# A change to a kernel

A Trainium2 kernel in raw Bass. Each change is traced through the code before it is run; then its result is given, and at the end why.

## The inputs

From the reference program:

~~~python
D_MODEL = 4096
BATCH = 1
SEQ = 256
DEPTH = 1
CHUNK = 64
Q_BLOCK = 128
HEAD_DIM = 128
ATTN_WIDTH = D_MODEL // 2
ATTN_HEADS = ATTN_WIDTH // HEAD_DIM
RNN_WIDTH = D_MODEL // 2
RNN_BLOCKS = 16
RNN_BLOCK_DIM = RNN_WIDTH // RNN_BLOCKS
CONV_W = 4
RG_C = 8.0
N_BRANCH = 2
EPS = 1e-6
IN_SPLITS = (ATTN_WIDTH, ATTN_WIDTH, ATTN_WIDTH, ATTN_WIDTH, ATTN_HEADS, RNN_WIDTH, RNN_WIDTH)
IN_COLS = sum(IN_SPLITS)
kernel_name = "hybrid_fox_rglru_gated_merge"
_drawn_inputs = setup_inputs
def setup_inputs(seed: int = 0) -> dict:
    key = jax.random.key(seed)
    ks = jax.random.split(key, 24)
    D = D_MODEL
    f32 = jnp.float32
    nrm = lambda k, shape, s: jax.random.normal(k, shape, f32) * s
    x = nrm(ks[0], (BATCH, SEQ, D), 1.0)
    c = nrm(ks[1], (BATCH, D), 1.0)
    w_ada = nrm(ks[2], (D, 3 * D), 0.5 * D ** -0.5)
    b_ada = nrm(ks[3], (3 * D,), 0.02)
    norm_w = 1.0 + nrm(ks[4], (D,), 0.02)
    w_in = nrm(ks[5], (D, IN_COLS), D ** -0.5)
    b_f = 3.0 + nrm(ks[6], (ATTN_HEADS,), 0.5)
    q_norm_w = 1.0 + nrm(ks[7], (HEAD_DIM,), 0.02)
    k_norm_w = 1.0 + nrm(ks[8], (HEAD_DIM,), 0.02)
    conv_w = nrm(ks[9], (CONV_W, RNN_WIDTH), CONV_W ** -0.5)
    conv_b = nrm(ks[10], (RNN_WIDTH,), 0.02)
    w_rg_a = nrm(ks[11], (RNN_BLOCKS, RNN_BLOCK_DIM, RNN_BLOCK_DIM), RNN_BLOCK_DIM ** -0.5)
    b_rg_a = nrm(ks[12], (RNN_WIDTH,), 0.02)
    w_rg_x = nrm(ks[13], (RNN_BLOCKS, RNN_BLOCK_DIM, RNN_BLOCK_DIM), RNN_BLOCK_DIM ** -0.5)
    b_rg_x = nrm(ks[14], (RNN_WIDTH,), 0.02)
    a_base = jax.random.uniform(ks[15], (RNN_WIDTH,), f32, 0.9, 0.999)
    sig_l = a_base ** (1.0 / RG_C)
    lru_lambda = jnp.log(sig_l) - jnp.log1p(-sig_l)
    w_br_attn = nrm(ks[16], (ATTN_WIDTH, D), ATTN_WIDTH ** -0.5)
    w_br_rnn = nrm(ks[17], (RNN_WIDTH, D), RNN_WIDTH ** -0.5)
    w_gate = nrm(ks[18], (D, N_BRANCH * D), D ** -0.5)
    b_gate = nrm(ks[19], (N_BRANCH * D,), 0.02)
    w_out = nrm(ks[20], (D, D), D ** -0.5)
    return {"x": x, "c": c, "w_ada": w_ada, "b_ada": b_ada, "norm_w": norm_w,
            "w_in": w_in, "b_f": b_f, "q_norm_w": q_norm_w, "k_norm_w": k_norm_w,
            "conv_w": conv_w, "conv_b": conv_b, "w_rg_a": w_rg_a, "b_rg_a": b_rg_a,
            "w_rg_x": w_rg_x, "b_rg_x": b_rg_x, "lru_lambda": lru_lambda,
            "w_br_attn": w_br_attn, "w_br_rnn": w_br_rnn, "w_gate": w_gate,
            "b_gate": b_gate, "w_out": w_out}
def setup_inputs(seed=0):
    import zlib
    import numpy as np
    out = dict(_drawn_inputs(seed))
    spreads = {}
    factors = {'b_ada': 3.884,
     'norm_w': 8.0,
     'b_f': 6.715,
     'q_norm_w': 8.0,
     'k_norm_w': 8.0,
     'conv_b': 6.569,
     'w_rg_a': 2.871,
     'b_rg_a': 64.0,
     'b_rg_x': 41.322,
     'b_gate': 21.846}
    for name, (base, spread) in spreads.items():
        noise = np.random.default_rng([zlib.crc32(name.encode()), seed]).standard_normal(out[name].shape)
        drawn = base * np.exp(spread * noise) if base else spread * noise
        out[name] = __import__('jax').numpy.asarray(drawn.astype(out[name].dtype))
    for name, factor in factors.items():
        out[name] = (out[name] * factor).astype(out[name].dtype)
    return out
~~~

## The kernel

This version passes the check below. Parts that the changes do not touch are left out, as marked.

~~~python
from contextlib import ExitStack
import concourse.bass as bass
from concourse import mybir
F32 = mybir.dt.float32
F32R = mybir.dt.float32r
ALU = mybir.AluOpType
ACT = mybir.ActivationFunctionType
AX = mybir.AxisListType
P = 128
D = 4096
SEQ = 256
NT = SEQ // P
KT = D // P
HEADS = 16
WIDTH = HEADS * P
BLOCKS = WIDTH // P
TAPS = 4
EPS = 1e-6
CW = 512
UK = 2
BPJ = CW // P
LAND = 4
PARTS = 2
ACCS = 2
CH = D // CW
GU = D // (UK * P)
RU = WIDTH // (UK * P)
XR_COL = 4 * WIDTH + HEADS
K_BLK, V_BLK, ZA_BLK, XR_BLK, ZR_BLK = 16, 32, 48, 64, 80
GROUPS = 8
ADA_T = D // P
KPG = KT // GROUPS
FIRST_SLOTS = 16
FIRST_ACC = 3
# ... lines 35 to 74 left out
for place, job in enumerate(ENDING):
    kind, blk0, col0 = KINDS[place // 4]
    COLUMNS[job] = (kind, place % 4, blk0 + place % 4 * BPJ, col0 + place % 4 * CW)
JOBS = []
UNITS = []
# ... lines 80 to 86 left out
for cc in range(CH):
    add_job("ga", cc, GU, 0)
    add_job("ba", cc, RU, 0)
N_R = len(UNITS)
for cc in range(CH):
    add_job("gr", cc, GU, 0)
    add_job("br", cc, RU, 0)
N_O = len(UNITS)
for cc in range(CH):
    add_job("out", cc, GU, 0)
N_ALL = len(UNITS)
# ... lines 98 to 103 left out
    if kind == "w" and index[1]:
        by_act += 1
        FREED.append(("act", by_act))
    else:
        by_dve += 1
        FREED.append(("dve", by_dve))
FINAL = {}
for j, (kind, index, *_) in enumerate(JOBS):
    if kind == "w" and index[2]:
        FINAL[COLUMNS[index[0]][:2]] = j
def is_silu(j):
    kind, index, *_ = JOBS[j]
    return kind == "w" and index[2] and COLUMNS[index[0]][0] in ("za", "zr")
EMPTY_AT, SILU_AT = {}, {}
for j in range(len(JOBS)):
    if FREED[j][0] == "dve":
        EMPTY_AT.setdefault(last_unit(j) + 2, []).append(j)
    if is_silu(j):
        SILU_AT[last_unit(j) + 4] = j
N_F = group_last(GROUPS - 1) + READY + 1
STATS_AT, n_stats, stat_u = {}, 0, 0
for what, blk0 in (("q", 0), ("k", K_BLK)):
    for i in range(4):
        stat_u = max(stat_u, last_unit(FINAL[what, i]) + 3)
        for b in range(BPJ):
            for t in range(NT):
                if len(STATS_AT.get(stat_u, [])) == 3:
                    stat_u += 1
                STATS_AT.setdefault(stat_u, []).append((FINAL[what, i], blk0 + i * BPJ + b, t))
N_RQK = stat_u + 1
N_HEAD = max(N_RQK + 4, last_unit(FINAL["v", 3]) + 3)
HEAD_STEPS = ("turn", "score", "probs", "value", "y")
PE_ORDER = ("score", "value", "y", "probs", "turn")
ACT_ORDER = ("turn", "probs", "score", "y")
DVE_ORDER = ("score", "probs", "value", "y")
HEADS_AT = {}
for h in range(HEADS):
    for i, step in enumerate(HEAD_STEPS):
        HEADS_AT.setdefault(N_HEAD + (h + i) * 5 // 2, {})[step] = h
N_HEADS_END = max(HEADS_AT)
FROW_AT = {}
for h in range(HEADS):
    FROW_AT.setdefault(N_F + 26 if h < 2 else N_HEAD + (h - 1) * 5 // 2 + 4, []).append(h)
assert N_HEADS_END + 2 <= N_A + GU
RG_EVERY = 10
RSUM_AT = [N_R + (q + 1) * 2 * (GU + RU) for q in range(CH // 2)]
RG_START = [N_HEADS_END + 3 + RG_EVERY * n for n in range(BLOCKS)]
assert RG_START[-1] + RG_EVERY + 10 <= N_R + 5
MT_AT = {N_O - RU + 1 + 2 * k: k for k in range(CH)}
RES_AT = {}
for q in range(CH // 2):
    for t in range(RES_TILES):
        RES_AT[N_R + q * 2 * (GU + RU) + 5 + t * 5 // 4] = (q, t)
class Steps:
    def __init__(self, eng, sem):
        self.eng, self.sem, self.n = eng, sem, 0
        self.last = None
    def did(self, instruction, sem=None, value=None):
        if sem is None:
            self.n += 1
            instruction.then_inc(self.sem, 1)
            self.last = (self.sem, self.n)
        else:
            instruction.then_inc(sem, 1)
            self.last = (sem, value)
    def sync(self):
        if self.last is not None:
            self.eng.wait_ge(*self.last)
def build(nc, x, c, w_ada, b_ada, norm_w, w_in, b_f, q_norm_w, k_norm_w, conv_w, conv_b,
          w_rg_a, b_rg_a, w_rg_x, b_rg_x, lru_lambda, w_br_attn, w_br_rnn, w_gate, b_gate,
          w_out, y):
    ctx = ExitStack()
    with ctx:
        top = [(nc.sbuf_base + 31) // 32 * 32]
        def region(nbytes):
            at = top[0]
            top[0] += (nbytes + 31) // 32 * 32
            assert top[0] <= nc.sbuf_usable_end
            return at
        def at(name, shape, dt, offset):
            return nc.alloc_sbuf_tensor_at(name, shape, dt, offset=offset)
# ... lines 185 to 195 left out
        acc = at("acc", [P, GROUPS, 2, CW], F32, r_hi)
        acc_lo = at("acc_lo", [P, GROUPS, 2, CW], F32R, r_hi)
# ... lines 198 to 202 left out
        ada_first = at("ada_first", [P, FIRST_SLOTS, 2, CW], F32, blk(32))
        ya_hi = at("ya_hi", [P, HEADS, NT, P], F32R, blk(0))
        ya_lo = at("ya_lo", [P, HEADS, NT, P], F32R, blk(K_BLK))
        yr_hi = at("yr_hi", [P, BLOCKS, NT, P], F32R, blk(XR_BLK))
        yr_lo = at("yr_lo", [P, BLOCKS, NT, P], F32R, blk(ZR_BLK))
        merged = at("merged", [P, CH, NT, CW], F32, blk(V_BLK))
        res_gate = at("res_gate", [P, CH, CW], F32, blk(0))
        res_land = at("res_land", [P, RES_SLOTS, 2 * CW], F32, blk(K_BLK))
        x_out = at("x_out", [P, 2, NT, CW], F32, blk(XR_BLK))
        land = at("land", [P, LAND, UK, CW], F32, r_land)
        w_hi = at("w_hi", [P, PARTS, UK, CW], F32R, r_whi)
        w_lo = at("w_lo", [P, PARTS, UK, CW], F32R, r_wlo)
# ... lines 215 to 225 left out
        sp = at("sp", [P, 2, BLOCKS], F32, region(128))
        spt = at("spt", [P, 6, BLOCKS], F32, region(384))
# ... lines 228 to 235 left out
        ada_ring = at("ada_ring", [P, RING, 2, CW], F32, r_scr)
        acc_hi = {g: at(f"acc_hi{g}", [P, 2, CW], F32R, r_hi + (g + 2) * 4 * K if g + 2 < GROUPS else r_scr + 8 * K)
# ... lines 238 to 251 left out
        gate = at("gate", [P, NT, CW], F32, r_scr)
# ... lines 253 to 259 left out
        racc = at("racc", [P, 2 * CW], F32, r_scr + 4 * K)
        racc_lo = at("racc_lo", [P, 2 * CW], F32R, r_scr + 4 * K)
        racc_hi = at("racc_hi", [P, 2 * CW], F32R, r_scr + 8 * K)
        otmp = at("otmp", [P, NT, CW], F32, r_scr)
        ps_acc = psum("ps_acc", [P, ACCS, NT, CW])
# ... lines 265 to 276 left out
        turned_bank = lambda i: ps_acc[:, i // NT % ACCS, i % NT].rearrange("p (k t d) -> p k t d", k=2, t=NT)
# ... lines 278 to 282 left out
        split_done, unit_done = sem("split_done"), sem("unit_done")
        acc_free, acc_copied = sem("acc_free"), sem("acc_copied")
        ada_used, ada_by_pe, dve_step = sem("ada_used"), sem("ada_by_pe"), sem("dve_step")
# ... lines 286 to 320 left out
        ot_rdy, out_rdy = sem("ot_rdy"), sem("out_rdy")
        stored = [sem(f"stored{i}") for i in range(2)]
# ... lines 323 to 328 left out
        y_v = y.rearrange("b (t p) n -> p (b t) n", p=P)
        def weights(n):
# ... lines 331 to 334 left out
            col += COLUMNS[index[0]][3] if kind == "w" else index * CW
            return src[:, k * UK:(k + 1) * UK, col:col + CW]
# ... lines 337 to 364 left out
        def _(sp_):
            def load(n):
                if n >= LAND:
                    sp_.wait_ge(split_done, n - LAND + 1)
                sp_.dma_start(land[:, n % LAND], weights(n)).then_inc(landed[n % LAND], 16)
            def load_ada(a):
                src = ada_v[:, a % ADA_T, 0:2, a // ADA_T * CW:(a // ADA_T + 1) * CW]
                if a < ADA_T:
                    if a - FIRST_SLOTS in FIRST_BY_PE:
                        sp_.wait_ge(ada_by_pe, FIRST_BY_PE.index(a - FIRST_SLOTS) + 1)
                    elif a >= FIRST_SLOTS:
                        sp_.wait_ge(ada_used, ada_done(a - FIRST_SLOTS))
                    sp_.dma_start(ada_first[:, a % FIRST_SLOTS], src).then_inc(ada_first_in[a % FIRST_SLOTS], 16)
                else:
                    b = a - ADA_T
                    if b >= RING:
                        sp_.wait_ge(ada_used, ada_done(a - RING))
                    sp_.dma_start(ada_ring[:, b % RING], src).then_inc(ada_in[b % RING], 16)
            sp_.dma_start(cvec[:], c.rearrange("b (p t) -> (b p) t", t=ADA_T)).then_inc(c_in, 16)
            for t in range(NT):
                sp_.dma_start(x_full[:, t, :], x_v[:, t, :]).then_inc(x_in[t], 16)
# ... lines 386 to 392 left out
            for n in range(N_ALL):
# ... lines 394 to 396 left out
                if n == N_F:
                    sp_.wait_ge(ada_used, ada_done(GROUPS * ADA_T - 1))
                    sp_.dma_start(wf[:], w_in_v[:, :, 4 * WIDTH:XR_COL]).then_inc(wf_in, 16)
                if n == N_F + 22:
                    sp_.wait_ge(f_sum, 1)
                    sp_.dma_start(f_dram, ff[:]).then_inc(f_kept, 16)
                for h in FROW_AT.get(n, []):
                    if h >= 2:
                        sp_.wait_ge(fh_rdy, (h - 1) * 3)
                    else:
                        sp_.wait_ge(f_kept, 16)
                    sp_.dma_start(f_row[:, h % 2], f_dram[h:h + 1, :].to_broadcast([P, SEQ])).then_inc(f_row_in[h % 2], 16)
                for b in range(BLOCKS):
                    if n == RG_START[b] + 6:
                        if b == 0:
                            sp_.wait_ge(scored, HEADS)
                        else:
                            sp_.wait_ge(rg_done, b)
                        sp_.dma_start(wrg[:, 0], w_rg_a[b]).then_inc(wrg_in, 16)
                        sp_.dma_start(wrg[:, 1], w_rg_x[b]).then_inc(wrg_in, 16)
                if N_A <= n < N_O:
                    g, u = divmod(n - N_A, GU + RU)
                    if u == (GU if g == 0 else 6):
                        if g == 0:
                            sp_.wait_ge(scored, HEADS)
                        elif g <= CH:
                            sp_.wait_ge(acc_free, FREED[N_W_JOBS + 2 * g - 1][1])
                        else:
                            sp_.wait_ge(gate_used, g - CH)
                        for t in range(NT):
                            sp_.dma_start(gate[:, t], b_gate_v[:, g * CW:(g + 1) * CW].to_broadcast([P, CW])
                                          ).then_inc(bias_in, 16)
                if n == N_R + 4:
                    sp_.wait_ge(unit_done, N_R)
                if n in RES_AT:
                    q, t = RES_AT[n]
                    i = q * RES_TILES + t
                    if i >= RES_SLOTS:
                        sp_.wait_ge(res_used, i - RES_SLOTS + 1)
                    sp_.dma_start(res_land[:, i % RES_SLOTS], ada_v[:, t, 2, q * 2 * CW:(q + 1) * 2 * CW]
                                  ).then_inc(res_in[i % RES_SLOTS], 16)
                if N_R <= n < N_O and (n - N_R) % (2 * (GU + RU)) == 8:
                    q = (n - N_R) // (2 * (GU + RU))
                    sp_.dma_start(res_gate[:, 2 * q:2 * q + 2].rearrange("p a n -> p (a n)"),
                                  b_ada_v[:, 2 * D + q * 2 * CW:2 * D + (q + 1) * 2 * CW]
                                  .to_broadcast([P, 2 * CW])).then_inc(rbias_in, 16)
                if n >= N_O:
                    cc, u = divmod(n - N_O, GU)
                    if cc == 0 and u == 6:
                        sp_.wait_ge(unit_done, N_O)
                    if u == 8:
                        if cc >= 2:
                            sp_.wait_ge(stored[cc % 2], cc // 2 * 16)
                        sp_.dma_start(x_out[:, cc % 2], x_v[:, :, cc * CW:(cc + 1) * CW]
                                      ).then_inc(xo_in[cc % 2], 16)
                    if u == 10 and cc >= 1:
                        sp_.wait_ge(out_rdy, cc)
                        sp_.dma_start(y_v[:, :, (cc - 1) * CW:cc * CW], x_out[:, (cc - 1) % 2]
                                      ).then_inc(stored[(cc - 1) % 2], 16)
            for t in range(NT):
                sp_.wait_ge(out_rdy, CH + t)
                sp_.dma_start(y_v[:, t, (CH - 1) * CW:], x_out[:, 1, t]).then_inc(stored[1], 16)
            sp_.wait_ge(stored[0], 16 * CH // 2)
            sp_.wait_ge(stored[1], 16 * CH // 2 + 16)
        @block.scalar
        def _(act):
            def hi(n):
                act.wait_ge(landed[n % LAND], n // LAND * 16 + 16)
                if n >= PARTS:
                    act.wait_ge(hi_used, n - PARTS + 1)
                    act.wait_ge(split_done, n - PARTS + 1)
                act.activation(w_hi[:, n % PARTS], land[:, n % LAND], ACT.Copy).then_inc(hi_rdy, 1)
            def scale_x(i):
                for t in range(NT):
                    part = x_full[:, t, i * 1024:(i + 1) * 1024]
                    act.activation(part, part, ACT.Copy, scale=rstd[:, t:t + 1]).then_inc(xs_rdy, 1)
            def take_xt(i):
                act.wait_ge(xt_t, i + 1)
                act.activation(xt[:, 2 * i:2 * i + 2], turned_bank(i), ACT.Copy).then_inc(xt_rdy, 1)
            def round_sums(g):
                if g == GROUPS - 1:
                    act.wait_ge(ada_used, ada_done(GROUPS * ADA_T - 1))
                else:
                    act.wait_ge(ada_used, ada_done((g + 1) * ADA_T - 1))
                act.activation(acc_hi[g][:], acc[:, g], ACT.Copy).then_inc(sums_hi, 1)
            def mod_tiles(g, kks):
                act.wait_ge(modc_rdy, g)
                if g == 1:
                    act.wait_ge(xt_rdy, KT // 2)
                for kk in kks:
                    part = xt[:, g * KPG + kk].rearrange("p t d -> p (t d)")
                    act.activation(part, part, ACT.Identity, bias=modc[:, 0, kk:kk + 1], scale=modc[:, 1, kk:kk + 1]
                                   ).then_inc(mod_rdy, 1)
            def round_h(g):
                act.wait_ge(mod_rdy, g * KPG)
                part = slice(g * KPG, (g + 1) * KPG)
                act.activation(h_hi[:, part], xt[:, part], ACT.Copy).then_inc(h_rnd, 1)
# ... lines 494 to 496 left out
            def mod_first(k):
                part = xt[:, k].rearrange("p t d -> p (t d)")
                act.activation(part, part, ACT.Identity, bias=modc[:, 0, k:k + 1], scale=modc[:, 1, k:k + 1]
# ... lines 500 to 540 left out
            def head_step(step, h):
                if step == "turn":
# ... lines 543 to 549 left out
                if step == "score":
# ... lines 551 to 557 left out
                if step == "probs":
# ... lines 559 to 594 left out
            for n in range(PARTS, N_ALL):
                hi(n)
                j = UNITS[n - PARTS][0]
                if n - PARTS == last_unit(j) and FREED[j][0] == "act":
                    act.wait_ge(unit_done, n - PARTS + 1)
                    b0 = COLUMNS[JOBS[j][1][0]][2]
                    act.activation(store[:, b0:b0 + BPJ].rearrange("p b t d -> p t b d"),
                                   ps_acc[:, j % ACCS].rearrange("p t (b d) -> p t b d", d=P), ACT.Copy
# ... lines 603 to 635 left out
                if n - 1 in EMPTY_AT:
                    for j in EMPTY_AT[n - 1]:
                        if is_silu(j):
# ... lines 639 to 641 left out
                            act.activation(store[:, b0:b0 + BPJ].rearrange("p b t d -> p t b d"),
                                           ps_acc[:, j % ACCS].rearrange("p t (b d) -> p t b d", d=P),
                                           ACT.Sigmoid).then_inc(z_sig, 1)
                for step in ACT_ORDER:
                    if step in HEADS_AT.get(n - 2, {}):
                        head_step(step, HEADS_AT[n - 2][step])
                for b in range(BLOCKS):
# ... lines 649 to 663 left out
        def _(dve):
            st = Steps(dve, dve_step)
            def lo(n):
                dve.wait_ge(hi_rdy, n + 1)
                if n >= PARTS:
                    dve.wait_ge(unit_done, n - PARTS + 1)
                dve.tensor_tensor(w_lo[:, n % PARTS], land[:, n % LAND], w_hi[:, n % PARTS].bitcast(F32),
                                  ALU.subtract).then_inc(split_done, 1)
            def ada(a):
# ... lines 673 to 681 left out
                if a == ADA_T - 1:
                    dve.wait_ge(ada_used, ada_done(a) - 2)
                    for part in (slice(0, CW // 2), slice(CW // 2, CW)):
                        sums = acc[:, FIRST_ACC, :, part]
                        dve.scalar_tensor_tensor(sums, ada_first[:, t % FIRST_SLOTS, :, part], cvec[:, t:t + 1], sums,
                                                 ALU.mult, ALU.add).then_inc(ada_used, 1)
                    return
                if t == 0:
                    ins = dve.tensor_scalar(flat, src, cvec[:, 0:1], None, ALU.mult)
                else:
                    dve.wait_ge(ada_used, ada_done(a) - 1)
                    ins = dve.scalar_tensor_tensor(flat, src, cvec[:, t:t + 1], flat, ALU.mult, ALU.add)
                ins.then_inc(ada_used, 1)
            def mod_columns(k0, k1, bank, sums, *signal):
# ... lines 696 to 699 left out
                dve.wait_ge(colsum, sums)
                part = slice(k0 % KPG, k0 % KPG + k1 - k0)
                bias = cols[:, 0:2 * KT].rearrange("p (s k) -> p s k", s=2)
                if k0 // KPG in WIDE:
                    turned_sums = acc[:, k0 // KPG]
                    for i, rows in enumerate((ps_c, ps_d)):
                        st.did(dve.transpose(turned_sums[:, i], rows[:]))
                    st.sync()
                    for q in range(P // 32):
                        own = slice(q * 32, q * 32 + 32)
                        found = turned_sums[own].rearrange("p s (k b) -> p s k b", k=KPG)[:, :, :, q * 32]
                        st.did(dve.tensor_tensor(modc[own, :, part], found, bias[own, :, k0:k1], ALU.add))
                else:
                    st.did(dve.tensor_tensor(modc[:, :, part], found, bias[:, :, k0:k1], ALU.add))
                st.sync()
                st.did(dve.scalar_tensor_tensor(modc[:, 1, part], modc[:, 1, part], 1.0,
                                                cols[:, 2 * KT + k0:2 * KT + k1], ALU.add, ALU.mult), *signal)
            def mod_tile(k):
                part = xt[:, k].rearrange("p t d -> p (t d)")
                kk = k % KPG
                return dve.tensor_scalar(part, part, modc[:, 1, kk:kk + 1], modc[:, 0, kk:kk + 1], ALU.mult, ALU.add)
# ... lines 721 to 736 left out
            def log1p_ratio(t):
                st.did(dve.tensor_scalar(t(2), t(1), 2.0, None, ALU.add))
                st.sync()
                st.did(dve.reciprocal(t(2), t(2)))
            def log1p_square(t):
                st.sync()
                st.did(dve.tensor_tensor(t(3), t(1), t(2), ALU.mult))
                st.sync()
                st.did(dve.tensor_tensor(t(4), t(3), t(3), ALU.mult))
                st.sync()
                st.did(dve.tensor_scalar(t(2), t(4), 1.0 / (2 * LOG1P_TERMS + 1), None, ALU.mult))
            def log1p_terms(t, top, low):
                for k in range(top, low - 1, -1):
                    st.sync()
                    st.did(dve.scalar_tensor_tensor(t(2), t(2), 1.0 / (2 * k + 1), t(4), ALU.add, ALU.mult))
            def log1p_end(t):
                st.sync()
                st.did(dve.scalar_tensor_tensor(t(2), t(2), 1.0, t(3), ALU.add, ALU.mult))
            dve.wait_ge(c_in, 16)
            dve.wait_ge(c_sig, 1)
            st.did(dve.tensor_tensor(cvec[:], cvec[:], csig[:], ALU.mult), silu_c, 1)
            st.sync()
            def params():
                dve.wait_ge(cols_t, 1)
                st.did(dve.tensor_copy(cols[:, 0:98], bank4[:, 0:98]))
                dve.wait_ge(cols_t, 2)
                st.did(dve.tensor_copy(prm[:], bank5[:, 0:P]))
                st.sync()
                st.did(dve.scalar_tensor_tensor(cols[:, 98:99], cols[:, 96:97], float(P) ** -0.5,
                                                cols[:, 97:98], ALU.mult, ALU.mult), cols_rdy, 1)
                st.did(dve.scalar_tensor_tensor(spt[:, 0], prm[:, 112:128], -1.0, prm[:, 112:128], ALU.mult,
                                                ALU.max), sp_in, 1)
            def softplus(off):
                part = lambda k: spt[:, k]
                if off == 0:
                    dve.wait_ge(sp_e, 1)
                    log1p_ratio(part)
                    log1p_square(part)
                if off == 1:
                    log1p_terms(part, 6, 4)
                if off == 2:
                    log1p_terms(part, 3, 1)
                if off == 3:
                    log1p_end(part)
                    st.did(dve.tensor_scalar(spt[:, 5], prm[:, 112:128], -1.0, 0.0, ALU.mult, ALU.max))
                    st.sync()
                    st.did(dve.scalar_tensor_tensor(spt[:, 5], spt[:, 2], 2.0, spt[:, 5], ALU.mult, ALU.add))
                    st.sync()
                    st.did(dve.tensor_scalar(sp[:, 0], spt[:, 5], 8.0, None, ALU.mult))
                    st.did(dve.tensor_scalar(sp[:, 1], spt[:, 5], -8.0, None, ALU.mult))
            for a in range(ADA_T):
# ... lines 788 to 791 left out
                if a == 6:
                    dve.wait_ge(ss_rdy, NT)
                    dve.tensor_scalar(mx[:], mx[:], 1.0 / D, EPS, ALU.mult, ALU.add).then_inc(ms_rdy, 1)
# ... lines 795 to 801 left out
            for k in range(KPG // 2):
                dve.wait_ge(h_rnd, k + 1)
                st.did(mod_tile(k))
# ... lines 805 to 810 left out
            def empty(j):
                kind, index, *_ = JOBS[j]
                par = j % ACCS
                dve.wait_ge(unit_done, last_unit(j) + 1)
                if kind == "w":
                    b0 = COLUMNS[index[0]][2]
                    part = store[:, b0:b0 + BPJ]
                    view = ps_acc[:, par].rearrange("p t (b d) -> p b t d", d=P)
# ... lines 819 to 821 left out
                    if is_silu(j):
                        dve.tensor_tensor(view, view, part, ALU.add).then_inc(z_sum, 1)
                    else:
                        dve.tensor_tensor(part, view, part, ALU.add).then_inc(acc_free, 1)
                if kind in ("ga", "gr"):
                    g = index + (CH if kind == "gr" else 0)
                    dve.wait_ge(bias_in, g * 32 + 32)
                    dve.tensor_tensor(gate[:], ps_acc[:, par], gate[:], ALU.add).then_inc(acc_free, 1)
                if kind == "ba":
                    dve.wait_ge(gate_rdy, index + 1)
                    dve.tensor_tensor(merged[:, index], ps_acc[:, par], gate[:], ALU.mult).then_inc(acc_free, 1)
                if kind == "br":
                    dve.wait_ge(gate_rdy, CH + index + 1)
                    dve.tensor_tensor(gate[:], ps_acc[:, par], gate[:], ALU.mult).then_inc(acc_free, 1)
                    dve.wait_ge(acc_free, FREED[j][1])
                    dve.tensor_tensor(merged[:, index], merged[:, index], gate[:], ALU.add).then_inc(gate_used, 1)
                if kind == "out" and index < CH - 1:
                    dve.wait_ge(xo_in[index % 2], index // 2 * 16 + 16)
                    if index:
                        dve.wait_ge(out_rdy, index)
                    dve.wait_ge(rg_rdy, CH)
                    dve.tensor_tensor(otmp[:], ps_acc[:, par], res_gate[:, index].unsqueeze(1)
                                      .to_broadcast([P, NT, CW]), ALU.mult).then_inc(acc_free, 1)
                    dve.wait_ge(acc_free, FREED[j][1])
                    dve.tensor_tensor(x_out[:, index % 2], x_out[:, index % 2], otmp[:], ALU.add
                                      ).then_inc(out_rdy, 1)
            def silu_mul(j):
                b0 = COLUMNS[JOBS[j][1][0]][2]
                part = store[:, b0:b0 + BPJ]
                dve.tensor_tensor(part, ps_acc[:, j % ACCS].rearrange("p t (b d) -> p b t d", d=P), part,
                                  ALU.mult).then_inc(acc_free, 1)
            def f_step(off):
                part = lambda k: lt[:, k]
                if off == 7:
                    dve.wait_ge(bf_in, 16)
                    dve.wait_ge(f_shift, 1)
                    st.did(dve.scalar_tensor_tensor(lt[:, 5], bank4[0:HEADS, 0:SEQ], bf_col[:], f_more[:], ALU.add,
                                                    ALU.add))
                    st.sync()
                    st.did(dve.scalar_tensor_tensor(lt[:, 0], lt[:, 5], -1.0, lt[:, 5], ALU.mult, ALU.max), lf_in, 1)
                if off == 10:
                    dve.wait_ge(lf_e, 1)
                    log1p_ratio(part)
                if off == 11:
                    log1p_square(part)
                if off == 12:
                    log1p_terms(part, 6, 5)
                if off == 13:
                    log1p_terms(part, 4, 3)
                if off == 14:
                    log1p_terms(part, 2, 1)
                if off == 15:
                    log1p_end(part)
                    st.did(dve.tensor_scalar(lt[:, 5], lt[:, 5], 0.0, None, ALU.min))
                    st.sync()
                    st.did(dve.scalar_tensor_tensor(lt[:, 5], lt[:, 2], -2.0, lt[:, 5], ALU.mult, ALU.add))
                if off == 16:
                    st.did(dve.memset(lt[:, 4], 1.0))
                    st.sync()
                    dve.tensor_tensor_scan(ff[:], lt[:, 4], lt[:, 5], 0.0, ALU.mult, ALU.add).then_inc(f_sum, 1)
# ... lines 882 to 884 left out
            def head_pre(h):
# ... lines 886 to 889 left out
                for s in range(2):
                    dve.tensor_tensor(qn[:, s], qk[:, s, h], r[:, s, h].unsqueeze(2).to_broadcast([P, NT, P]),
                                      ALU.mult).then_inc(qn_rdy, 1)
            def head_step(step, h):
                if step == "score":
                    dve.wait_ge(scored, h + 1)
                    dve.wait_ge(fh_rdy, h * 3 + 3)
                    st.did(dve.tensor_tensor(ps_s, ps_s, f_diff[:], ALU.subtract), masked, h + 1)
# ... lines 898 to 902 left out
                if step == "probs":
                    dve.wait_ge(pr_rdy, 2 * h + 2)
                    dve.reciprocal(rden[:, h % 2], den[:, h % 2]).then_inc(rden_rdy, 1)
                if step == "value":
# ... lines 907 to 910 left out
                    for t in range(NT):
                        dve.scalar_tensor_tensor(yt[:, t], ps_o[:, t], rden[:, h % 2, t:t + 1], store[:, ZA_BLK + h, t],
                                                 ALU.mult, ALU.mult).then_inc(y_rdy, 1)
# ... lines 914 to 917 left out
            def rg_step(off, n):
                if off == 7:
                    dve.wait_ge(tap0, n + 1)
                    for back in range(1, TAPS):
                        tap = n + 16 * (TAPS - 1 - back)
                        st.did(dve.scalar_tensor_tensor(
                            xc[:, back:], rt[n % 2][:, 0:2].rearrange("p a b -> p (a b)")[:, :SEQ - back],
                            prm[:, tap:tap + 1], xc[:, back:], ALU.mult, ALU.add),
                            *((xc_rdy, n + 1) if back == TAPS - 1 else ()))
                        st.sync()
                if off == RG_EVERY + 2:
                    dve.wait_ge(ri_rdy, n * 4 + 3)
                    st.did(dve.tensor_scalar(bx[:], th[:], 1.0, None, ALU.add))
                    st.sync()
                    st.did(dve.reciprocal(bx[:], bx[:]))
                if off == RG_EVERY + 3:
                    st.sync()
                    dve.scalar_tensor_tensor(bx[:], th[:], 1.3e-35, bx[:], ALU.max, ALU.mult
                                             ).then_inc(m2_rdy, 1)
                if off == RG_EVERY + 5:
# ... lines 938 to 941 left out
                    for b in (ri[:, 1], xc[:]):
                        st.did(dve.tensor_tensor(bx[:], bx[:], b, ALU.mult))
                        st.sync()
                    st.did(dve.tensor_tensor_scan(hh[:], av[:], bx[:], 0.0, ALU.mult, ALU.add))
                    st.sync()
                    st.did(dve.tensor_tensor(hh[:], rt[n % 2][:, 2:4].rearrange("p a b -> p (a b)"), hh[:],
                                             ALU.mult), hh_rdy, n + 1)
# ... lines 949 to 953 left out
            def res_sum(q, t):
# ... lines 955 to 957 left out
                if t == 0:
                    if q:
                        dve.wait_ge(rsum, q)
                    else:
                        dve.wait_ge(yr_rdy, BLOCKS)
                    ins = dve.tensor_scalar(racc[:], src, cvec[:, 0:1], None, ALU.mult)
                else:
                    dve.wait_ge(res_used, i)
                    ins = dve.scalar_tensor_tensor(racc[:], src, cvec[:, t:t + 1], racc[:], ALU.mult, ALU.add)
# ... lines 967 to 975 left out
            for n in range(N_ALL):
# ... lines 977 to 979 left out
                if n >= PARTS:
# ... lines 981 to 1003 left out
                if n == N_RQK:
                    dve.wait_ge(stat, 2 * HEADS * NT)
                    dve.tensor_scalar(rqk[:], rqk[:], 1.0 / P, EPS, ALU.mult, ALU.add).then_inc(stat_ms, 1)
                if n == N_RQK + 2:
                    dve.wait_ge(stat_sq, 1)
                    st.did(dve.reciprocal(rqk[:], rqk[:]))
                    st.sync()
                for step in DVE_ORDER:
                    if step in HEADS_AT.get(n - 2, {}):
                        head_step(step, HEADS_AT[n - 2][step])
                if "turn" in HEADS_AT.get(n + 1, {}):
                    head_pre(HEADS_AT[n + 1]["turn"])
                for b in range(BLOCKS):
                    rg_step(n - RG_START[b], b)
                if n in RES_AT:
                    res_sum(*RES_AT[n])
                if n + 1 in RSUM_AT:
                    q = RSUM_AT.index(n + 1)
                    dve.wait_ge(racc_h, q + 1)
                    dve.tensor_tensor(racc_lo[:], racc[:], racc_hi[:].bitcast(F32), ALU.subtract
                                      ).then_inc(racc_rdy, 1)
                if n - 2 in RSUM_AT:
                    q = RSUM_AT.index(n - 2)
                    dve.wait_ge(rsum, q + 1)
                    dve.wait_ge(rbias_in, q * 16 + 16)
                    for i, bank in enumerate((ps_c, ps_d)):
                        dve.tensor_tensor(res_gate[:, 2 * q + i], bank[:], res_gate[:, 2 * q + i], ALU.add
                                          ).then_inc(rg_rdy, 1)
                if n - 2 in MT_AT:
                    mt_lo(MT_AT[n - 2])
            j, cc = len(JOBS) - 1, CH - 1
            dve.wait_ge(xo_in[1], CH // 2 * 16)
            dve.wait_ge(out_rdy, cc)
            for t in range(NT):
                dve.wait_ge(unit_done, N_ALL - 1 + t + 1)
                st.did(dve.tensor_tensor(otmp[:, t], ps_acc[:, j % ACCS, t], res_gate[:, cc], ALU.mult))
                st.sync()
                dve.tensor_tensor(x_out[:, 1, t], x_out[:, 1, t], otmp[:, t], ALU.add).then_inc(out_rdy, 1)
        @block.tensor
        def _(pe):
            def left(n):
                j, k = UNITS[n]
                parts = {"ba": (ya_hi, ya_lo), "br": (yr_hi, yr_lo)}.get(JOBS[j][0], (h_hi, h_lo))
                return [lambda kk, t, part=part: part[:, k * UK + kk, t] for part in parts]
            def unit(n):
                j, k = UNITS[n]
                l_hi, l_lo = left(n)
                first, last = n == JOBS[j][2], n == last_unit(j)
                par = j % ACCS
                if first and j >= ACCS:
                    who, count = FREED[j - ACCS]
                    pe.wait_ge(freed_sem[who], count)
                pe.wait_ge(hi_rdy, n + 1)
                if n == N_ALL - 1:
                    last_unit_by_rows(par, l_hi, l_lo, n)
                    return
                if n < UK:
                    for kk in range(UK):
                        pe.wait_ge(h_rnd, n * UK + kk + 1)
                        for t in range(NT):
                            pe.matmul(ps_acc[:, par, t], l_hi(kk, t), w_hi[:, n % PARTS, kk], start=first and kk == 0,
                                      stop=False)
                    pe.wait_ge(split_done, n + 1)
                    low = [(kk, t) for kk in range(UK) for t in range(NT)]
                    for kk, t in low[:-1]:
                        pe.matmul(ps_acc[:, par, t], l_hi(kk, t), w_lo[:, n % PARTS, kk], start=False, stop=False)
                    for kk in range(UK):
                        pe.wait_ge(h_rdy, 3 if n else kk + 1)
                        for t in range(NT):
                            ins = pe.matmul(ps_acc[:, par, t], l_lo(kk, t), w_hi[:, n % PARTS, kk], start=False,
                                            stop=last and (kk, t) == (UK - 1, 0))
                    ins.then_inc(hi_used, 1)
                    kk, t = low[-1]
                    pe.matmul(ps_acc[:, par, t], l_hi(kk, t), w_lo[:, n % PARTS, kk], start=False, stop=last
                              ).then_inc(unit_done, 1)
                    return
                for kk in range(UK):
                    for t in range(NT):
                        pe.matmul(ps_acc[:, par, t], l_hi(kk, t), w_hi[:, n % PARTS, kk],
                                  start=first and kk == 0, stop=False)
                        ins = pe.matmul(ps_acc[:, par, t], l_lo(kk, t), w_hi[:, n % PARTS, kk], start=False,
                                        stop=False)
                ins.then_inc(hi_used, 1)
                low_weights(n, par, l_hi, last)
            def low_weights(n, par, l_hi, last):
                pe.wait_ge(split_done, n + 1)
                for kk in range(UK):
                    for t in range(NT):
                        ins = pe.matmul(ps_acc[:, par, t], l_hi(kk, t), w_lo[:, n % PARTS, kk],
                                        start=False, stop=last and kk == UK - 1)
                ins.then_inc(unit_done, 1)
            def last_unit_by_rows(par, l_hi, l_lo, n):
                for t in range(NT):
                    for kk in range(UK):
                        pe.matmul(ps_acc[:, par, t], l_hi(kk, t), w_hi[:, n % PARTS, kk], start=False, stop=False)
                        pe.matmul(ps_acc[:, par, t], l_lo(kk, t), w_hi[:, n % PARTS, kk], start=False, stop=False)
                    if t == 0:
                        pe.wait_ge(split_done, n + 1)
                    for kk in range(UK):
                        ins = pe.matmul(ps_acc[:, par, t], l_hi(kk, t), w_lo[:, n % PARTS, kk],
                                        start=False, stop=kk == UK - 1)
                    ins.then_inc(unit_done, 1)
            def first_tile(a, kks):
                pe.wait_ge(ada_first_in[a % FIRST_SLOTS], a // FIRST_SLOTS * 16 + 16)
                for kk in kks:
                    for s in range(2):
                        ins = pe.matmul(first_columns(s, kk)[:, 0:1],
                                        ada_first[:, a % FIRST_SLOTS, s, kk * P:(kk + 1) * P], cvec[:, a:a + 1],
                                        start=a == FIRST_BY_PE[0] and s == 0 and kk % (KPG // 2) == 0, stop=False,
                                        skip_group_check=True)
                return ins
            def first_sums(kks):
                pe.wait_ge(ones_rdy, 1)
                for kk in kks:
                    for s in range(2):
                        ins = pe.matmul(first_columns(s, kk), acc[:, FIRST_ACC, s, kk * P:(kk + 1) * P],
                                        ones_r[:].bitcast(F32),
                                        start=False, stop=True, skip_group_check=True)
                ins.then_inc(colsum, 1)
            def sum_ada(g):
                if g > 1:
                    pe.wait_ge(modc_rdy, g - 1)
                else:
                    pe.wait_ge(first_modc, 2)
                if g in WIDE:
                    pe.wait_ge(sums_lo, WIDE.index(g) + 1)
                    for s, rows in enumerate((ps_c, ps_d)):
                        pe.matmul(rows[:], ones_r[:], acc_hi[g][:, s], start=True, stop=False)
                        ins = pe.matmul(rows[:], ones_r[:], acc_lo[:, g, s], start=False, stop=True)
                    ins.then_inc(colsum, 1)
                    return
                pe.wait_ge(ada_used, ada_done((g + 1) * ADA_T - 1))
                for s in range(2):
# ... lines 1137 to 1140 left out
            def f_product():
                pe.wait_ge(wf_rdy, 1)
                pe.wait_ge(f_zero, 1)
                for k in range(KT):
                    h_parts = [a[:, k].rearrange("p t n -> p (t n)") for a in (h_hi, h_lo)]
                    pe.matmul(bank4[0:3 * HEADS, 0:SEQ], wf_parts[:, k].rearrange("p c h -> p (c h)"), h_parts[0],
                              start=k == 0, stop=False, skip_group_check=True)
                    ins = pe.matmul(bank4[0:HEADS, 0:SEQ], wf_parts[:, k, 0], h_parts[1], start=False,
                                    stop=k == KT - 1, skip_group_check=True)
                ins.then_inc(f_done, 1)
            def head_step(step, h):
                if step == "turn":
# ... lines 1153 to 1161 left out
                if step == "score":
# ... lines 1163 to 1169 left out
                if step == "probs":
# ... lines 1171 to 1176 left out
                if step == "value":
# ... lines 1178 to 1243 left out
            for half in range(2):
                pe.wait_ge(ada_used, ada_done(ADA_T - 2) + 1 + half)
                first_sums(range(half * KPG // 2, (half + 1) * KPG // 2))
            for _ in range(WARM // 4):
                pe.transpose(bank5[:, 0:P], ident[:], ident[:])
            groups_seen = 0
            for n in range(N_ALL):
                j, k = UNITS[n]
                if n < N_A and k // 2 > groups_seen:
                    groups_seen = k // 2
                    pe.wait_ge(h_rdy, groups_seen + 3)
                if n == N_A + GU:
                    pe.wait_ge(ya_rdy, HEADS)
                if n == N_R + GU:
                    pe.wait_ge(yr_rdy, BLOCKS)
                if N_O <= n < N_O + GU and k % 2 == 0:
                    pe.wait_ge(mt_rdy, k // 2 + 1)
                unit(n)
                for g in range(1, GROUPS):
                    if n == group_last(g) + (g in WIDE):
                        sum_ada(g)
                if n == N_F + 4:
                    f_product()
                if n == N_F + 19:
                    pe.wait_ge(f_sum, 1)
                    for t in range(NT):
                        ins = pe.transpose(bank4[:, t * HEADS:(t + 1) * HEADS], ff[:, t * P:(t + 1) * P],
                                           ident[0:HEADS, 0:HEADS])
                    ins.then_inc(f_turned, 1)
                for step in PE_ORDER:
                    if step in HEADS_AT.get(n, {}):
                        head_step(step, HEADS_AT[n][step])
                for b in range(BLOCKS):
                    rg_step(n - RG_START[b], b)
                if n in RSUM_AT:
                    q = RSUM_AT.index(n)
                    pe.wait_ge(racc_rdy, q + 1)
                    if q:
                        pe.wait_ge(rg_rdy, 2 * q)
                    for i, bank in enumerate((ps_c, ps_d)):
                        pe.matmul(bank[:], ones_r[:], racc_hi[:, i * CW:(i + 1) * CW], start=True, stop=False)
                        ins = pe.matmul(bank[:], ones_r[:], racc_lo[:, i * CW:(i + 1) * CW], start=False, stop=True)
                    ins.then_inc(rsum, 1)
                if n in MT_AT:
                    mt_turn(MT_AT[n])
_INS = ["x", "c", "w_ada", "b_ada", "norm_w", "w_in", "b_f", "q_norm_w", "k_norm_w", "conv_w", "conv_b",
        "w_rg_a", "b_rg_a", "w_rg_x", "b_rg_x", "lru_lambda", "w_br_attn", "w_br_rnn", "w_gate", "b_gate",
        "w_out"]
def kernel(**inputs):
    import numpy as np
    import concourse.bacc as bacc
    from concourse.bass_utils import run_bass_kernel_spmd
    nc = bacc.Bacc("TRN2", target_bir_lowering=False, num_devices=1)
    arrays, args = {}, []
    for name in _INS:
        a = np.ascontiguousarray(inputs[name])
        arrays[f"in_{name}"] = a
        args.append(nc.dram_tensor(f"in_{name}", a.shape, mybir.dt.from_np(a.dtype), kind="ExternalInput").ap())
    out = nc.dram_tensor("out_y", (1, SEQ, D), F32, kind="ExternalOutput").ap()
    build(nc, *args, out)
    r = run_bass_kernel_spmd(nc, [arrays], core_ids=[0])
    return r.results[0]["out_y"]
~~~

## The check

Each version is built for the chip and then run in the instruction-level simulator with its race detector on. The run must end, and the outputs must be finite and agree with the reference within bounds. A version can fail by a data race, a semaphore race, a deadlock, NaN or inf, wrong values, a read of memory that it has not written, or a refusal by the build. The simulator fills memory that was never written with NaN and refuses most reads of bytes that still belong to an earlier tile. The race detector takes semaphore waits and drains, with what follows from them, as order. Queue order serves between TensorE's matmuls and transposes, except in the row-tile case below; on another engine it does not order a compute instruction's write after an earlier compute instruction's read, whatever the distance. It also counts as data races, when nothing orders them, two engines on one PSUM bank and 32-partition quadrant, reads included; two matmuls from different row tiles of one tiling mode into one bank and quadrant; and two Pool instructions in which different Q7 cores both read or both write the same 16 partitions, the cores being counted from each operand's start partition. A wait on an engine's compute instruction covers its earlier compute instructions. Most reads of SBUF or PSUM bytes last written under another tensor's name are refused, padding included.

## Change 1, to the kernel above

~~~diff
--- before.py
+++ after.py
@@ -150,6 +150,7 @@
 RG_START = [N_HEADS_END + 3 + RG_EVERY * n for n in range(BLOCKS)]
 assert RG_START[-1] + RG_EVERY + 10 <= N_R + 5
 MT_AT = {N_O - RU + 1 + 2 * k: k for k in range(CH)}
+LAST_PARTS = [(0, slice(0, CW)), (1, slice(0, CW // 2)), (1, slice(CW // 2, CW))]
 RES_AT = {}
 for q in range(CH // 2):
     for t in range(RES_TILES):
@@ -453,11 +454,11 @@
                         sp_.wait_ge(out_rdy, cc)
                         sp_.dma_start(y_v[:, :, (cc - 1) * CW:cc * CW], x_out[:, (cc - 1) % 2]
                                       ).then_inc(stored[(cc - 1) % 2], 16)
-            for t in range(NT):
-                sp_.wait_ge(out_rdy, CH + t)
-                sp_.dma_start(y_v[:, t, (CH - 1) * CW:], x_out[:, 1, t]).then_inc(stored[1], 16)
+            for i, (t, part) in enumerate(LAST_PARTS):
+                sp_.wait_ge(out_rdy, CH + i)
+                sp_.dma_start(y_v[:, t, (CH - 1) * CW:][:, part], x_out[:, 1, t, part]).then_inc(stored[1], 16)
             sp_.wait_ge(stored[0], 16 * CH // 2)
-            sp_.wait_ge(stored[1], 16 * CH // 2 + 16)
+            sp_.wait_ge(stored[1], 16 * (CH // 2 - 1) + 16 * len(LAST_PARTS))
         @block.scalar
         def _(act):
             def hi(n):
@@ -1034,11 +1035,13 @@
             j, cc = len(JOBS) - 1, CH - 1
             dve.wait_ge(xo_in[1], CH // 2 * 16)
             dve.wait_ge(out_rdy, cc)
-            for t in range(NT):
-                dve.wait_ge(unit_done, N_ALL - 1 + t + 1)
-                st.did(dve.tensor_tensor(otmp[:, t], ps_acc[:, j % ACCS, t], res_gate[:, cc], ALU.mult))
+            for i, (t, part) in enumerate(LAST_PARTS):
+                dve.wait_ge(unit_done, N_ALL + i)
+                st.did(dve.tensor_tensor(otmp[:, t, part], ps_acc[:, j % ACCS, t, part], res_gate[:, cc, part],
+                                         ALU.mult))
                 st.sync()
-                dve.tensor_tensor(x_out[:, 1, t], x_out[:, 1, t], otmp[:, t], ALU.add).then_inc(out_rdy, 1)
+                dve.tensor_tensor(x_out[:, 1, t, part], x_out[:, 1, t, part], otmp[:, t, part], ALU.add
+                                  ).then_inc(out_rdy, 1)
         @block.tensor
         def _(pe):
             def left(n):
@@ -1093,15 +1096,18 @@
                                         start=False, stop=last and kk == UK - 1)
                 ins.then_inc(unit_done, 1)
             def last_unit_by_rows(par, l_hi, l_lo, n):
-                for t in range(NT):
+                for t, part in LAST_PARTS:
+                    sums = ps_acc[:, par, t, part]
                     for kk in range(UK):
-                        pe.matmul(ps_acc[:, par, t], l_hi(kk, t), w_hi[:, n % PARTS, kk], start=False, stop=False)
-                        pe.matmul(ps_acc[:, par, t], l_lo(kk, t), w_hi[:, n % PARTS, kk], start=False, stop=False)
+                        pe.matmul(sums, l_hi(kk, t), w_hi[:, n % PARTS, kk, part], start=False, stop=False,
+                                  skip_group_check=part.start > 0)
+                        pe.matmul(sums, l_lo(kk, t), w_hi[:, n % PARTS, kk, part], start=False, stop=False,
+                                  skip_group_check=part.start > 0)
                     if t == 0:
                         pe.wait_ge(split_done, n + 1)
                     for kk in range(UK):
-                        ins = pe.matmul(ps_acc[:, par, t], l_hi(kk, t), w_lo[:, n % PARTS, kk],
-                                        start=False, stop=kk == UK - 1)
+                        ins = pe.matmul(sums, l_hi(kk, t), w_lo[:, n % PARTS, kk, part], start=False, stop=kk == UK - 1,
+                                        skip_group_check=part.start > 0)
                     ins.then_inc(unit_done, 1)
             def first_tile(a, kks):
                 pe.wait_ge(ada_first_in[a % FIRST_SLOTS], a // FIRST_SLOTS * 16 + 16)
~~~

### Trace

1. The hunks in order.
 - A new constant `LAST_PARTS` lists (0, 0:512), (1, 0:256) and (1, 256:512).
 - The sync queue's tail stores three pieces of `x_out[:, 1]` into `y_v`, waits on `out_rdy` and `stored[1]`, and has a new final total.
 - The VectorE tail multiplies and adds three pieces. It touches `otmp`, `ps_acc`, `res_gate`, `x_out`, `unit_done`, `dve_step` and `out_rdy`.
 - `last_unit_by_rows` on TensorE issues three sets of matmuls into `ps_acc[:, par, t, part]`, with `skip_group_check` on the third, and raises `unit_done` three times.

2. Does `LAST_PARTS` cover the output chunk exactly? CW is 512, so t=0 is covered in one piece and t=1 as 0:256 plus 256:512. Nothing overlaps and nothing is missing. The constant sits after CW at module level, so every block can see the name.

3. Are the `out_rdy` counts right? `empty` raises it for index 0 to 6, which gives 7. The tail begins with `dve.wait_ge(out_rdy, cc)`, where cc = 7. The three adds then raise it to 8, 9 and 10, and the stores wait for `CH + i` = 8, 9, 10. The adds are issued on one in-order engine, and a wait on one covers the earlier ones, so store i follows add i.

4. Is the final total on `stored[1]` right? The loop stores chunk cc-1 for cc = 1..7, so the odd chunks 1, 3, 5 give 48. Three tail stores add 48, making 96. The new line gives 16*(4-1) + 16*3 = 96, which is the full count. `stored[0]` gets chunks 0, 2, 4, 6 and reaches 64 = 16*8//2. The earlier wait at cc=7, u=8 asks for `7 // 2 * 16` = 48 and is issued before the tail stores on the same queue, so those stores cannot fill its count.

5. Are the DMA shapes equal? `y_v[:, t, 3584:][:, part]` is [128, 512] or [128, 256], and `x_out[:, 1, t, part]` matches it. The innermost runs are contiguous, of 2048 or 1024 bytes. The partition dimension stays first on the SBUF side.

6. VectorE operands: for i=1, `otmp[:, 1, 0:256]`, `ps_acc[:, par, 1, 0:256]` and `res_gate[:, 7, 0:256]` are all [128, 256]. Only one tensor input comes from PSUM, as the Trainium skill's PSUM page requires. `st.sync()` stands between the multiply that writes `otmp` and the add that reads it. The add of chunk 6, which read `otmp`, is covered by `out_rdy` >= 7. The pieces of `x_out` are disjoint, and their load is covered by `xo_in[1]` >= 64.

7. `unit_done` counts: units 0 to N_ALL-2 give N_ALL-1. The last unit then raises it to N_ALL, N_ALL+1 and N_ALL+2. The VectorE waits are `N_ALL + i` for i = 0, 1, 2, so each piece's wait names its own last matmul and no count hangs. The printed waits on `unit_done` by other engines are for lower values.

8. TensorE arithmetic for the last unit, where N_ALL-1 is not the first unit of its job. Every matmul has `start=False`, so each adds to the sums from the previous fifteen units. Each part gets UK = 2 terms of hi×hi, lo×hi and hi×lo. For t=1 the weights are sliced by the same `part` as the output, so columns line up. `w_lo` is read only after the `split_done` wait in the t=0 part, and the later parts follow on the same queue. Values are right if nothing collides.

9. Does the group check object? The second part stops a group over 0:256 of the bank, and the third skips the check. How that check treats a group stopped on half of its columns is not in the printed code, and the Trainium skill does not say. `stop` itself has no observable effect on hardware according to its PSUM page. No refusal follows from these lines.

10. Which banks do the parts use? `ps_acc` is [P, ACCS, NT, CW] F32, and one [par, t] slice is 512*4 = 2048 bytes, exactly one bank. Part 0 uses the bank of t=0. Parts 1 and 2 use byte ranges 0:1024 and 1024:2048 of the single bank of t=1, on all 128 partitions and so all four quadrants.

11. What can run together? For i=0, VectorE reads the t=0 bank after `unit_done` >= N_ALL while TensorE writes the t=1 bank. Those banks differ, so that pair is clean. For i=1, VectorE waits for `unit_done` >= N_ALL+1 and reads `ps_acc[:, par, 1, 0:256]`. TensorE has raised N_ALL+1 on the last matmul of part 1, and goes straight on to part 2:
 - `pe.matmul(sums, l_hi(kk, t), w_hi[...part]...)` and `l_lo`, four matmuls over kk=0,1;
 - no wait, since `if t == 0` is false;
 - two more with `w_lo`.
 All six write columns 256:512 of that same bank.

12. Does anything order those six writes against the i=1 read? VectorE would need `unit_done` >= N_ALL+2 before the i=1 multiply, but it asks for that only at i=2. TensorE would need a wait on `dve_step` or `out_rdy` before part 2, and `last_unit_by_rows` has only the `split_done` wait in part 0. Disjoint columns do not help. The PSUM page of the Trainium skill says a TensorE write and a VectorE read on the same bank and quadrant collide even when their columns are disjoint, and the check counts this as a race. The pair is unordered on every schedule.

13. Weighing: store counts, tail waits, shapes and arithmetic all close. The overlap in the t=1 bank does not, and it needs no unlucky timing for a detector that works from waits. The group check is a minor possibility of an earlier refusal. The forecast is a data race: the VectorE multiply of piece (1, 0:256) against the TensorE matmuls of piece (1, 256:512).

Verdict before the run: it fails with a data race (chance of passing: 4 in 100).

### Result

The version failed with a data race.

~~~text
PsumBankConflict: PSUM bank conflict (core 0): DVE READ(ps_acc) and the earlier PE WRITE(ps_acc) both use PSUM bank 1, partitions 0-31, and nothing orders them: the earlier instruction is PE instruction #11381 and engine DVE is only synchronized with PE instructions through #11375.
Prior Instruction I-26350 :  PE Matmult out=[dt.float32@ps_acc_set+768:[[2048, 128], [1, 256]]] in=[dt.float32r@w_lo_68_set+1792:[[2048, 128], [1, 256]], dt.float32r@h_hi_49_set+8064:[[8192, 128], [1, 128]]] start_tensor_calc=False stop_tensor_calc=True tile_size=(128, 128) tile_position=(0, 0)  update:S[unit_done]++1
Current Instruction I-12673 : DVE TensorTensor wait:S[unit_done]>=897 out=[dt.float32@otmp_120_set+512:[[1024, 128], [1, 256]]] in=[dt.float32@ps_acc_set+512:[[2048, 128], [1, 256]], dt.float32@res_gate_63_set+3584:[[4096, 128], [1, 256]]] op=AluOpType.mult  update:S[dve_step]++1
~~~

## Trying a fix

Step 12 found it: the VectorE multiply waits for `unit_done` >= 897 (N_ALL + 1), covering PE #11375, while part 2's six matmuls end at #11381 in bank 1. Both t=1 multiplies must wait for N_ALL + 2; a TensorE wait would delay the matmuls.

~~~diff
--- before.py
+++ after.py
@@ -1037,5 +1037,5 @@
             dve.wait_ge(out_rdy, cc)
             for i, (t, part) in enumerate(LAST_PARTS):
-                dve.wait_ge(unit_done, N_ALL + i)
+                dve.wait_ge(unit_done, N_ALL + t * (len(LAST_PARTS) - 1))
                 st.did(dve.tensor_tensor(otmp[:, t, part], ps_acc[:, j % ACCS, t, part], res_gate[:, cc, part],
                                          ALU.mult))
~~~

The waits become 896, 898 and 898, and TensorE reaches 898, so none hangs. Both t=1 reads then follow every write to that bank; the t=0 read still meets writes to another bank only. Three multiplies, adds and stores remain, with their `out_rdy` and `stored[1]` counts. The remaining risk is the first read of columns 256:512, whose last matmuls skip the group check; an objection to an open group there seems unlikely. Chance of passing: 90 in 100.

The patched version passed the check.

The run confirms that waiting for `N_ALL` + 2 before both t=1 multiplies removes the race, and that reading columns 256:512 meets no objection; the patched version was not run on a chip. The patch cures the fault. It gives up the overlap of the first t=1 multiply with part 2's matmuls, and no printed wait now asks for `unit_done` >= `N_ALL` + 1. The three multiplies, adds and stores remain.

## Why change 1 failed

The rule is in the check's text and on the Trainium skill's PSUM page: two engines on one bank and quadrant collide, disjoint columns included. Before the change, the last unit's only `unit_done` increment for the t=1 bank came after TensorE's last matmul there. A chip would be harmed: the page reports `PSUM_COLLISION` and wrong read data when such accesses overlap in time. This kernel was not run on a chip.

The trace in hindsight. The forecast was right, by the true cause. Steps 10 to 12 decided it, and the message bears them out. Recounted, these numbers hold: `out_rdy` 8, 9, 10; `stored[1]` 48 + 48 = 96; fifteen earlier units of sixteen. Step 9 left open how the group check treats a group stopped on half a bank. The first run settles that it did not refuse the matmuls, since the simulator reached the race, and the patched version passed with the read of the other half as well.

To carry over. When an output tile is split into column pieces so that VectorE can drain one while TensorE fills the next, check that the pieces lie in different PSUM banks or quadrants. If they share one, the drain must be ordered against TensorE's writes to that bank, most simply by waiting for the last of them, since disjoint columns do not separate the engines.
